# A change to a kernel

A Trainium2 kernel in raw Bass for eight cores. Each change is traced through the code before it is run; then its result is given, and at the end why.

## The reference

~~~python
import jax, jax.numpy as jnp
from jax import lax
import numpy as np
D_MODEL = 2048
BATCH = 16
SEQ = 2048
DEPTH = 1
HEAD_DIM = 128
ATTN_PATTERNS = ((128, 1), (512, 4), (2048, 16))
N_GROUPS = len(ATTN_PATTERNS)
HEADS_PER_GROUP = 4
ATTN_QKV = N_GROUPS * HEADS_PER_GROUP * HEAD_DIM
ATTN_OUT = HEADS_PER_GROUP * HEAD_DIM
BLK = 128
CONV_WIDTH = 1024
CONV_K = 3
MEM_LEN = 256
MEM_HEADS = 4
MEM_HEAD_DIM = 256
MEM_W = MEM_HEADS * MEM_HEAD_DIM
N_BRANCH = 3
EPS = 1e-6
SPLIT_SIZES = (ATTN_QKV, ATTN_QKV, ATTN_QKV, ATTN_OUT,
               CONV_WIDTH, CONV_WIDTH, CONV_WIDTH, CONV_WIDTH,
               MEM_W, MEM_W, N_BRANCH * D_MODEL)
IN_COLS = int(sum(SPLIT_SIZES))
SPLIT_IDX = [int(i) for i in np.cumsum(SPLIT_SIZES)[:-1]]
kernel_name = "hybrid_dilated_attn_shortconv_memory_gated_merge"
def rms_norm(t, g):
    tf = t.astype(jnp.float32)
    y = tf * lax.rsqrt(jnp.mean(tf * tf, axis=-1, keepdims=True) + EPS) * g.astype(jnp.float32)
    return y.astype(t.dtype)
def banded_causal_attn(q, k, v, span):
    N, L, H, E = q.shape
    nb = -(-L // BLK)
    pad = nb * BLK - L
    q = jnp.pad(q, ((0, 0), (0, pad), (0, 0), (0, 0)))
    k = jnp.pad(k, ((0, 0), (BLK, pad), (0, 0), (0, 0)))
    v = jnp.pad(v, ((0, 0), (BLK, pad), (0, 0), (0, 0)))
    qb = q.reshape(N, nb, BLK, H, E)
    def two_blocks(t):
        t = t.reshape(N, nb + 1, BLK, H, E)
        return jnp.concatenate([t[:, :-1], t[:, 1:]], axis=2)
    kb, vb = two_blocks(k), two_blocks(v)
    s = jnp.einsum('nbqhe,nbkhe->nbhqk', qb.astype(jnp.float32), kb.astype(jnp.float32)) * (E ** -0.5)
    qpos = jnp.arange(BLK)[:, None] + BLK
    kpos = jnp.arange(2 * BLK)[None, :]
    rel = qpos - kpos
    band = (rel >= 0) & (rel <= span)
    valid = (jnp.arange(nb)[:, None] * BLK + kpos - BLK) >= 0
    mask = band[None] & valid[:, None, :]
    s = jnp.where(mask[None, :, None], s, -jnp.inf)
    m = jnp.max(s, axis=-1, keepdims=True)
    p = jnp.exp(s - m)
    den = jnp.sum(p, axis=-1, keepdims=True)
    o = jnp.einsum('nbhqk,nbkhe->nbqhe', p / den, vb.astype(jnp.float32))
    lse = (m + jnp.log(den))[..., 0]
    o = o.reshape(N, nb * BLK, H, E)[:, :L]
    lse = lse.transpose(0, 1, 3, 2).reshape(N, nb * BLK, H)[:, :L]
    return o, lse
def dilated_causal_attn(q, k, v, window, dilation):
    B, S, H, E = q.shape
    L = S // dilation
    def to_classes(t):
        return t.reshape(B, L, dilation, H, E).transpose(0, 2, 1, 3, 4).reshape(B * dilation, L, H, E)
    o, lse = banded_causal_attn(to_classes(q), to_classes(k), to_classes(v), window // dilation)
    o = o.reshape(B, dilation, L, H, E).transpose(0, 2, 1, 3, 4).reshape(B, S, H, E)
    lse = lse.reshape(B, dilation, L, H).transpose(0, 2, 1, 3).reshape(B, S, H)
    return o, lse
def setup_inputs(seed: int = 0) -> dict:
    key = jax.random.key(seed)
    ks = jax.random.split(key, 16)
    f32 = jnp.float32
    def w(k, shape, fan_in):
        return jax.random.normal(k, shape, f32) * (fan_in ** -0.5)
    def gain(k, shape):
        return 1.0 + 0.02 * jax.random.normal(k, shape, f32)
    return {
        "x": jax.random.normal(ks[0], (BATCH, SEQ, D_MODEL), f32),
        "mem": jax.random.normal(ks[1], (BATCH, MEM_LEN, D_MODEL), f32),
        "norm_g": gain(ks[2], (D_MODEL,)),
        "mem_norm_g": gain(ks[3], (D_MODEL,)),
        "w_in": w(ks[4], (D_MODEL, IN_COLS), D_MODEL),
        "attn_q_norm": gain(ks[5], (N_GROUPS, HEAD_DIM)),
        "attn_k_norm": gain(ks[6], (N_GROUPS, HEAD_DIM)),
        "conv_w": w(ks[7], (CONV_K, CONV_WIDTH), CONV_K),
        "mem_w_kv": w(ks[8], (D_MODEL, 2 * MEM_W), D_MODEL),
        "mem_q_norm": gain(ks[9], (MEM_HEAD_DIM,)),
        "mem_k_norm": gain(ks[10], (MEM_HEAD_DIM,)),
        "w_br_attn": w(ks[11], (ATTN_OUT, D_MODEL), ATTN_OUT),
        "w_br_conv": w(ks[12], (CONV_WIDTH, D_MODEL), CONV_WIDTH),
        "w_br_mem": w(ks[13], (MEM_W, D_MODEL), MEM_W),
        "w_out": w(ks[14], (D_MODEL, D_MODEL), D_MODEL),
    }
def reference(x, mem, norm_g, mem_norm_g, w_in, attn_q_norm, attn_k_norm, conv_w,
              mem_w_kv, mem_q_norm, mem_k_norm, w_br_attn, w_br_conv, w_br_mem, w_out):
    B, S, D = x.shape
    for _layer in range(DEPTH):
        h = rms_norm(x, norm_g)
        proj = jnp.einsum('bsd,dc->bsc', h, w_in)
        (q, k, v, z_attn, conv_b, conv_c, conv_v, z_conv,
         mem_q, z_mem, gates) = jnp.split(proj, SPLIT_IDX, axis=-1)
        q = q.reshape(B, S, N_GROUPS, HEADS_PER_GROUP, HEAD_DIM)
        k = k.reshape(B, S, N_GROUPS, HEADS_PER_GROUP, HEAD_DIM)
        v = v.reshape(B, S, N_GROUPS, HEADS_PER_GROUP, HEAD_DIM)
        outs, lses = [], []
        for g, (window, dilation) in enumerate(ATTN_PATTERNS):
            qg = rms_norm(q[:, :, g], attn_q_norm[g])
            kg = rms_norm(k[:, :, g], attn_k_norm[g])
            o, lse = dilated_causal_attn(qg, kg, v[:, :, g], window, dilation)
            outs.append(o)
            lses.append(lse)
        alpha = jax.nn.softmax(jnp.stack(lses, axis=0), axis=0)
        a = jnp.sum(alpha[..., None] * jnp.stack(outs, axis=0), axis=0)
        a = a.reshape(B, S, ATTN_OUT).astype(x.dtype) * jax.nn.silu(z_attn)
        u = conv_c * conv_v
        y = sum(conv_w[j] * jnp.pad(u, ((0, 0), (j, 0), (0, 0)))[:, :S] for j in range(CONV_K))
        c = conv_b * y * jax.nn.silu(z_conv)
        mh = rms_norm(mem, mem_norm_g)
        mkv = jnp.einsum('bmd,dc->bmc', mh, mem_w_kv)
        mk, mv = jnp.split(mkv, 2, axis=-1)
        M = mem.shape[1]
        mq = rms_norm(mem_q.reshape(B, S, MEM_HEADS, MEM_HEAD_DIM), mem_q_norm)
        mk = rms_norm(mk.reshape(B, M, MEM_HEADS, MEM_HEAD_DIM), mem_k_norm)
        mv = mv.reshape(B, M, MEM_HEADS, MEM_HEAD_DIM)
        ms = jnp.einsum('bshe,bmhe->bhsm', mq.astype(jnp.float32), mk.astype(jnp.float32)) * (MEM_HEAD_DIM ** -0.5)
        mp = jax.nn.softmax(ms, axis=-1)
        mo = jnp.einsum('bhsm,bmhe->bshe', mp, mv.astype(jnp.float32))
        mo = mo.reshape(B, S, MEM_W).astype(x.dtype) * jax.nn.silu(z_mem)
        gt = jax.nn.sigmoid(gates.astype(jnp.float32).reshape(B, S, N_BRANCH, D)).astype(x.dtype)
        merged = (gt[:, :, 0] * jnp.einsum('bsc,cd->bsd', a, w_br_attn)
                  + gt[:, :, 1] * jnp.einsum('bsc,cd->bsd', c, w_br_conv)
                  + gt[:, :, 2] * jnp.einsum('bsc,cd->bsd', mo, w_br_mem))
        x = x + jnp.einsum('bsd,de->bse', merged, w_out)
    return x
~~~

## The kernel

This version passes the check below. Parts that the changes do not touch are left out, as marked.

~~~python
import contextlib
import numpy as np
import ml_dtypes
import concourse.bass as bass
import concourse.mybir as mybir
from concourse.bass_utils import run_bass_kernel_spmd
F32 = mybir.dt.float32
BF16 = mybir.dt.bfloat16
AF = mybir.ActivationFunctionType
ALU = mybir.AluOpType
S = 2048
D = 2048
NKC = 16
INC = 17408
EPS = 1e-6
NW = 6
DEPTH = NW - 1
C_Q, C_K, C_V, C_ZA = 0, 1536, 3072, 4608
C_CB, C_CC, C_CV, C_CZ = 5120, 6144, 7168, 8192
C_MQ, C_MZ, C_G = 9216, 10240, 11264
DIL = (1, 4, 16)
class _Op:
    __slots__ = ("eng", "fn", "reads", "writes", "is_dma", "token", "pre", "deps", "need_sig", "idx")
class _Chan:
    def __init__(self, sems):
        self.sems = sems
        self.n = 0
def _parts(keys):
    out = []
    for k in keys:
        if isinstance(k, tuple) and k[0] == "bo" and len(k) == 2:
            out.extend(("bo", k[1], c) for c in range(4))
        else:
            out.append(k)
    return tuple(out)
class Prog:
    ENGS = ("pe", "act", "dve", "pool", "sp")
    def __init__(self, dry):
        self.dry = dry
        self.ops = []
    def op(self, eng, fn, reads=(), writes=()):
        if self.dry:
            return
        o = _Op()
        o.eng, o.fn, o.reads, o.writes, o.is_dma = eng, fn, _parts(reads), _parts(writes), False
        o.token = None
        o.pre = None
        self.ops.append(o)
    def dma(self, eng, fn, chan, reads=(), writes=()):
        if self.dry:
            return
        o = _Op()
        o.eng, o.fn, o.reads, o.writes, o.is_dma = eng, fn, _parts(reads), _parts(writes), True
        n = chan.n
        chan.n += 1
        R = len(chan.sems)
        o.token = (chan.sems[n % R], 16 * (n // R + 1))
        o.pre = (chan.sems[n % R], 16 * (n // R)) if n >= R else None
        self.ops.append(o)
    def analyze(self, eng_sems, epoch=4096):
# ... lines 61 to 100 left out
        for o in self.ops:
            if o.need_sig and not o.is_dma:
                n = cnt[o.eng]
                cnt[o.eng] += 1
                sems = eng_sems[o.eng]
                assert n // epoch < len(sems), "not enough engine semaphores"
                o.token = (sems[n // epoch], n % epoch + 1)
        return cnt
    def emit(self, eng_name, eng):
        waited = {}
        for o in self.ops:
            if o.eng != eng_name:
                continue
            toks = [self.ops[d].token for d in o.deps]
            if o.pre is not None:
                toks.append(o.pre)
            for sem, val in toks:
# ... lines 118 to 126 left out
def build(nseq=2, debug=False):
    nc = bass.Bass("TRN2", target_bir_lowering=False)
    def din(name, shape, dt=F32):
        return nc.dram_tensor(name, list(shape), dt, kind="ExternalInput").ap()
# ... lines 131 to 149 left out
    y = nc.dram_tensor("y", [nseq, S, D], F32, kind="ExternalOutput").ap()
    dbg = None
    if debug:
        dbg = nc.dram_tensor("dbg", [128, 36 * 2048], BF16, kind="ExternalOutput").ap()
    def dscr(name, nblk, nk):
        return nc.dram_tensor(name, [nblk, 128, nk, 128], BF16, kind="Internal").ap()
    ws = {
# ... lines 157 to 161 left out
        "out": nc.dram_tensor("ws_out", [16, 128, 4, 512], BF16, kind="Internal").ap(),
    }
    mts = nc.dram_tensor("mts", [4, 128, 16, 512], BF16, kind="Internal").ap()
# ... lines 165 to 174 left out
    with es:
        def sb(name, shape, dt):
            return es.enter_context(nc.sbuf_tensor(name, list(shape), dt))
        hT = sb("hT", [128, 16, 2048], BF16)
        bo = sb("bo", [128, 20, 2048], BF16)
        Db = sb("Db", [128, 4, 2048], BF16)
        wp = sb("wp", [128, NW, 2048], BF16)
        tmp = sb("tmp", [128, 7, 512], F32)
        ub = sb("ub", [128, 2, 514], F32)
# ... lines 184 to 191 left out
        gmq = sb("gmq", [128, 2], F32)
        gmk = sb("gmk", [128, 2], F32)
        cw = sb("cw", [128, 3, 8], F32)
        sml = sb("sml", [128, 16], F32)
        psb = [es.enter_context(nc.psum_tensor("ps%d" % i, [128, 512], F32)) for i in range(8)]
        def sem(name):
            return es.enter_context(nc.semaphore(name))
        eng_sems = {e: [sem("s_%s_%d" % (e, i)) for i in range(6)] for e in ("pe", "act", "dve", "pool")}
        eng_sems["sp"] = []
        ch_w = _Chan([sem("c_w%d" % i) for i in range(NW)])
        ch_cv = _Chan([sem("c_cv%d" % i) for i in range(8)])
        ch_x = _Chan([sem("c_x%d" % i) for i in range(4)])
        ch_st = _Chan([sem("c_st%d" % i) for i in range(4)])
        ch_n = _Chan([sem("c_n%d" % i) for i in range(4)])
        ch_m = _Chan([sem("c_m%d" % i) for i in range(4)])
        ch_c = _Chan([sem("c_c%d" % i) for i in range(4)])
        def emit_all(P, plan):
            ps_idle = list(range(8))
            def ps_alloc():
                assert ps_idle, "all psum banks live"
                return ps_idle.pop(0)
            def ps_free(i):
                assert i not in ps_idle
                ps_idle.append(i)
            def PSB(i):
                return ("ps", i)
            def T(i):
                return tmp[:, i, :]
            def TB(i):
                return tmp[:, i, :].bitcast(BF16)
            def TK(i):
                return ("tmp", i)
            def BO(j, c=None):
                return ("bo", j) if c is None else ("bo", j, c)
            def mm(out, lhsT, rhs, start, stop, reads, writes):
                P.op("pe", lambda e: e.matmul(out, lhsT, rhs, start=start, stop=stop, skip_group_check=True),
                     reads, writes)
            def act(out, in_, func, reads, writes, scale=None, bias=None, accum_out=None):
                kw = {}
                if scale is not None:
                    kw["scale"] = scale
                if bias is not None:
                    kw["bias"] = bias
                if accum_out is not None:
                    kw["accum_out"] = accum_out
                P.op("act", lambda e: e.activation(out=out, in_=in_, func=func, **kw), reads, writes)
            def tt(eng, out, in0, in1, op, reads, writes):
                P.op(eng, lambda e: e.tensor_tensor(out=out, in0=in0, in1=in1, op=op), reads, writes)
            def stt(out, in0, scalar, in1, op0, op1, reads, writes):
                P.op("dve", lambda e: e.scalar_tensor_tensor(out=out, in0=in0, scalar=scalar, in1=in1,
                                                             op0=op0, op1=op1), reads, writes)
            def ts(eng, out, in0, scalar1, op0, reads, writes):
                P.op(eng, lambda e: e.tensor_scalar(out=out, in0=in0, scalar1=scalar1, scalar2=None, op0=op0),
                     reads, writes)
            def cp(eng, out, in_, reads, writes):
                if eng == "act":
                    P.op("act", lambda e: e.activation(out=out, in_=in_, func=AF.Copy), reads, writes)
                else:
                    P.op(eng, lambda e: e.tensor_copy(out=out, in_=in_), reads, writes)
            wst = {"req": [], "issued": 0, "consumed": 0, "conv": 0, "cap": NW, "gate": []}
            CONV_AHEAD = 32
            def w_convert_upto(n):
                paced = wst["cap"] + 3 * max(0, wst["consumed"] - NW) // 2
                while wst["conv"] < min(len(plan), n, paced):
                    for (name, j) in plan[wst["conv"]]:
                        convert(name, j, wst["gate"])
                    wst["conv"] += 1
            def w_issue(n):
                desc = plan[n]
                slot = n % NW
                off = 0
                for (name, j) in desc:
                    nk = wnk[name]
                    dst = wp[:, slot, off * 128:(off + nk) * 128]
                    src = ws[name][j].rearrange("p k c -> p (k c)")
                    P.dma("sp", lambda e, dst=dst, src=src: e.dma_start(out=dst, in_=src), ch_w,
                          reads=[("ws", name, j)], writes=[("w", slot)])
                    off += nk
            def w_prefetch(limit):
                w_convert_upto(limit + CONV_AHEAD - NW)
                while wst["issued"] < min(len(plan), limit):
                    w_issue(wst["issued"])
                    wst["issued"] += 1
            def wget_group(descs, hold=0):
                descs = [tuple(d) for d in descs]
                if P.dry:
                    wst["req"].extend(descs)
                    return [(None, None)] * len(descs)
                n0 = wst["consumed"]
                assert len(descs) <= NW
                for i, d in enumerate(descs):
                    assert plan[n0 + i] == d, (n0 + i, plan[n0 + i], d)
                w_convert_upto(n0 + CONV_AHEAD)
                while wst["issued"] < min(len(plan), n0 + NW - hold):
                    w_issue(wst["issued"])
                    wst["issued"] += 1
                wst["consumed"] += len(descs)
                out = []
                for i in range(len(descs)):
                    slot = (n0 + i) % NW
                    out.append((wp[:, slot, :].rearrange("p (k c) -> p k c", c=128), ("w", slot)))
                return out
            def wget(*desc):
                return wget_group([desc])[0]
            conv_done = set()
            def convert(name, j, gate):
                if (name, j) in conv_done:
                    return
                conv_done.add((name, j))
                dst = ws[name][j]
                src = wsrc[name][j // 4, j % 4] if name == "out" else wsrc[name][j]
                P.dma("pool", lambda e: e.dma_start(out=dst, in_=src), ch_cv, reads=gate, writes=[("ws", name, j)])
            def cdma(dst, src, key):
                P.dma("sp", lambda e: e.dma_start(out=dst, in_=src, allow_slow_non_contiguous=True), ch_c, writes=[key])
            def constants():
                with nc.allow_non_contiguous_dma(reason="tiny const loads"):
                    cdma(gq[:], attn_q_norm.rearrange("g e -> e g"), "gq")
                    cdma(gk[:], attn_k_norm.rearrange("g e -> e g"), "gk")
                    cdma(m01[:], c_m01, "m01")
                    cdma(m2[:], c_m2, "m2")
                    cdma(m0[:], c_m0, "m0")
                    cdma(cw[:], conv_w.rearrange("j (c p) -> p j c", p=128), "cw")
                    cdma(gmq[:], mem_q_norm.rearrange("(e p) -> p e", p=128), "gmq")
                    cdma(gmk[:], mem_k_norm.rearrange("(e p) -> p e", p=128), "gmk")
            if not P.dry:
                cdma(ident[:], c_ident, "ident")
                P.op("dve", lambda e: e.memset(ones[:], 1.0), writes=["ones"])
            def norm_transpose(tiles, xslots, eng, first):
                xs = [bo[:, k:k + 2, :].rearrange("p a b -> p (a b)").bitcast(F32) for k in xslots]
                xk = [[BO(k), BO(k + 1)] for k in xslots]
                order = [i % len(xs) for i in range(len(tiles))]
                if not first:
                    xs.append(Db[:, 2:4, :].rearrange("p a b -> p (a b)").bitcast(F32))
                    xk.append([("mT", k) for k in range(8, 16)])
                    order = [i % 3 for i in range(15)] + [0, 1, 0]
                slot_of = dict(enumerate(order))
                if first:
                    gb, gbk = bo[:, 8:10, :].rearrange("p a b -> p (a b)").bitcast(F32), [BO(8), BO(9)]
                else:
                    gb, gbk = tmp[:, 0:4, :].rearrange("p a b -> p (a b)"), [TK(k) for k in range(4)]
                hb = [Db[:, 0, :], Db[:, 1, :]]
                hbk = [[("mT", k) for k in range(4)], [("mT", k) for k in range(4, 8)]]
                nt = len(tiles)
                chan = ch_n if eng == "pool" else ch_x
                def load(i):
                    src = tiles[i][0]
                    P.dma(eng, lambda e, s3=slot_of[i], src=src: e.dma_start(out=xs[s3], in_=src), chan, writes=xk[slot_of[i]])
                def gain(i):
                    gvec = tiles[i][1]
                    if i == 0 or tiles[i - 1][1] is not gvec:
                        P.dma(eng, lambda e: e.dma_start(out=gb, in_=gvec.partition_broadcast(128)), chan, writes=gbk)
                def stats(i):
                    s3, s = slot_of[i], i % 2
                    ssq = sml[:, s:s + 1]
                    lnv = sml[:, 2 + s:3 + s]
                    rstd = sml[:, 4 + s:5 + s]
                    act(hb[s], xs[s3], AF.Square, xk[s3], hbk[s] + [("ssq", s)], accum_out=ssq)
                    act(lnv, ssq, AF.Ln, [("ssq", s)], [("lnv", s)], scale=1.0 / D, bias=EPS)
                    act(rstd, lnv, AF.Exp, [("lnv", s)], [("rstd", s)], scale=-0.5)
                def scaled(i):
                    s3, s = slot_of[i], i % 2
                    rstd = sml[:, 4 + s:5 + s]
                    stt(hb[s], xs[s3], rstd, gb, ALU.mult, ALU.mult, xk[s3] + gbk + [("rstd", s)], hbk[s])
                def turned(i):
                    s = i % 2
                    dstT, col, dst_keys = tiles[i][2:5]
                    for half in range(2):
                        b_ = ps_alloc()
                        pv = psb[b_][:].bitcast(BF16)
                        for q in range(8):
                            kc = half * 8 + q
                            o_ = pv[:, q * 128:(q + 1) * 128]
                            i_ = hb[s][:, kc * 128:(kc + 1) * 128]
                            P.op("pe", lambda e, o_=o_, i_=i_: e.transpose(o_, i_, ident[:]),
                                 hbk[s] + ["ident"], [PSB(b_)])
                        dst = dstT[:, half * 8:(half + 1) * 8, col:col + 128]
                        srcp = pv.rearrange("p (q t) -> p q t", t=128)
                        cp("act" if half == 0 else "dve", dst, srcp, [], [PSB(b_)] + dst_keys[half])
                        ps_free(b_)
                gain(0)
                for i in range(len(xs)):
                    load(i)
                yield
                for i in range(nt + 1):
                    if i >= 1:
                        turned(i - 1)
                    if first:
                        yield
                    if i < nt:
                        if i:
                            gain(i)
                        stats(i)
                        scaled(i)
                        for k in range(i + 1, nt):
                            if order[k] == order[i]:
                                load(k)
                                break
                    yield
            def HT(*cs):
                return [("hT", half, c) for half in range(2) for c in cs]
            def proj_fm(wv, wk, c):
                b_ = ps_alloc()
                for kc in range(NKC):
                    mm(psb[b_][:], wv[:, kc, :], hT[:, kc, c * 512:(c + 1) * 512], kc == 0, kc == NKC - 1,
                       [wk] + HT(c), [PSB(b_)])
                return b_
            def rms_a(banks, t_sq):
                sqv = TB(t_sq)
                for i, b_ in enumerate(banks):
                    act(sqv[:, i * 512:(i + 1) * 512], psb[b_][:], AF.Square, [], [PSB(b_), TK(t_sq)])
            def rms_b1(banks, t_sq):
                sqv = TB(t_sq)
                n = len(banks)
                sb_ = ps_alloc()
                for i in range(n):
                    mm(psb[sb_][:], ones[:], sqv[:, i * 512:(i + 1) * 512], i == 0, i == n - 1,
                       ["ones", TK(t_sq)], [PSB(sb_)])
                return sb_
            def rms_b2(banks, sb_, gains, outs, out_keys, ndim, t_r, view=None):
                view = view or (lambda a: a)
                act(T(t_r), psb[sb_][:], AF.Ln, [], [PSB(sb_), TK(t_r)], scale=1.0 / ndim, bias=EPS)
                ps_free(sb_)
                act(T(t_r), T(t_r), AF.Exp, [], [TK(t_r)], scale=-0.5)
                for i, b_ in enumerate(banks):
                    stt(outs[i], view(psb[b_][:]), gains[i], view(T(t_r)), ALU.mult, ALU.mult,
                        [TK(t_r)] + gains_keys, [PSB(b_)] + out_keys[i])
                    ps_free(b_)
            pend = []
            def flush_pending():
                todo = pend[:]
                del pend[:]
                for f in todo:
                    f()
            rr = {"n": 0}
            def qk_chunk(wv, wk, c, gain, dst, out_key):
                out, view = dst
                b_ = proj_fm(wv, wk, c)
                flush_pending()
                k = rr["n"] % 2
                rr["n"] += 1
                t_sq, t_r = (0, 1) if k == 0 else (5, 4)
                rms_a([b_], t_sq)
                def fin():
                    sb_ = rms_b1([b_], t_sq)
                    rms_b2([b_], sb_, [gain], [out], [out_key], 128, t_r, view)
                pend.append(fin)
            gains_keys = ["gq", "gk", "gmq", "gmk"]
            def silu_exp(zb, t):
                act(T(t), psb[zb][:], AF.Exp, [], [PSB(zb), TK(t)], scale=-1.0)
                act(T(t), T(t), AF.Ln, [], [TK(t)], bias=1.0)
                act(T(t), T(t), AF.Exp, [], [TK(t)], scale=-1.0)
            ykeys = []
            MK = [("mT", k) for k in range(4)]
            MV = [("mT", k) for k in range(4, 8)]
            def memrows(si):
                if si == 0:
                    return bo[:, 10:12, :].rearrange("p a b -> p (a b)").rearrange("p (k t) -> p k t", t=256), [BO(10), BO(11)]
                return (Db[:, 2:4, :].rearrange("p a b -> p (a b)").rearrange("p (k t) -> p k t", t=256),
                        [("mT", k) for k in range(8, 16)])
            def norms(si, xslots, eng):
                mhT, MH = memrows(si)
                tiles = [(x[si, i * 128:(i + 1) * 128, :], norm_g, hT, i * 128, [[("hT", 0, i // 4)], [("hT", 1, i // 4)]])
                         for i in range(16)]
                tiles += [(mem[si, i * 128:(i + 1) * 128, :], mem_norm_g, mhT, i * 128, [MH, MH]) for i in range(2)]
                return norm_transpose(tiles, xslots, eng, si == 0)
            for si in range(nseq):
# ... lines 458 to 508 left out
                def convw(j):
                    return wget_group([[("in", (cb_ + j * 128) // 128)] for cb_ in (C_CZ, C_CB, C_CC, C_CV)])
                def conv_block(j, wts):
                    (wZ, kZ), (wB, kB), (wC, kC), (wV, kV) = wts
                    for c in range(4):
# ... lines 514 to 520 left out
                        ps_free(bZ)
                        yield
                        bB = proj_fm(wB, kB, c)
                        tt("dve", T(3), psb[bB][:], T(3), ALU.mult, [], [PSB(bB), TK(3)])
                        ps_free(bB)
                        yield
                        bC = proj_fm(wC, kC, c)
                        cp("act", u[:, 2:514], psb[bC][:], [], [PSB(bC), uk])
                        ps_free(bC)
                        yield
                        bV = proj_fm(wV, kV, c)
                        tt("dve", u[:, 2:514], psb[bV][:], u[:, 2:514], ALU.mult, [], [PSB(bV), uk])
# ... lines 533 to 538 left out
                        tt("pool", bo[:, 4 + j, c * 512:(c + 1) * 512], T(2), T(3), ALU.mult, [TK(2), TK(3)],
                           [BO(4 + j)])
                        yield
                sqt, mqt = Db[:, 2, 0:1024], Db[:, 2, 1024:2048]
                pts = [Db[:, 3, 0:1024], Db[:, 3, 1024:2048]]
                MSQ, MMQ = [("mT", 8), ("mT", 9)], [("mT", 10), ("mT", 11)]
                MP = [[("mT", 12), ("mT", 13)], [("mT", 14), ("mT", 15)]]
                def mem_q(u):
                    qb = []
                    for e in range(2):
                        qb.append(proj_fm(u["wq"][e][0], u["wq"][e][1], u["c"]))
                        act(sqt[:, e * 512:(e + 1) * 512], psb[qb[e]][:], AF.Square, [], [PSB(qb[e])] + MSQ)
                    u["qb"] = qb
                def mem_rms(u):
                    sb_ = ps_alloc()
                    for e in range(2):
                        mm(psb[sb_][:], ones[:], sqt[:, e * 512:(e + 1) * 512], e == 0, e == 1, ["ones"] + MSQ,
                           [PSB(sb_)])
                    rms_b2(u["qb"], sb_, [gmq[:, 0:1], gmq[:, 1:2]], [mqt[:, 0:512], mqt[:, 512:1024]],
                           [MMQ, MMQ], 256, 0)
                def mem_scores(u):
                    mh = u["mh"]
                    pk, pT = MP[u["n"] % 2], pts[u["n"] % 2]
                    stb = [ps_alloc(), ps_alloc()]
                    for mt in range(2):
                        for e in range(2):
                            mm(psb[stb[mt]][:], mkT[:, mh * 2 + e, mt * 128:(mt + 1) * 128],
                               mqt[:, e * 512:(e + 1) * 512], e == 0, e == 1, MK + MMQ, [PSB(stb[mt])])
                    for mt in range(2):
                        act(pT[:, mt * 512:(mt + 1) * 512], psb[stb[mt]][:], AF.Exp, [], [PSB(stb[mt])] + pk,
                            scale=256 ** -0.5)
                        ps_free(stb[mt])
# ... lines 571 to 580 left out
                            mm(psb[mob[e]][:], mv[:, mt, mh * 256 + e * 128:mh * 256 + (e + 1) * 128],
                               pT[:, mt * 512:(mt + 1) * 512], mt == 0, mt == 1, MV + pk, [PSB(mob[e])])
                    act(T(1), psb[dnb][:], AF.Ln, [], [PSB(dnb), TK(1)])
                    ps_free(dnb)
                    u["mob"] = mob
                def mem_z(u):
                    u["zb"] = []
                    for e in range(2):
                        zb = proj_fm(u["wz"][e][0], u["wz"][e][1], u["c"])
                        u["zb"].append(zb)
                        act(T(2 + e), psb[zb][:], AF.Exp, [], [PSB(zb), TK(2 + e)], scale=-1.0)
                        act(T(2 + e), T(2 + e), AF.Ln, [], [TK(2 + e)], bias=1.0)
                def mem_gate(u):
                    mh, c = u["mh"], u["c"]
                    cs = slice(c * 512, (c + 1) * 512)
                    for e in range(2):
                        t = 2 + e
                        tt("dve", T(t), T(t), T(1), ALU.add, [TK(1)], [TK(t)])
                        act(T(t), T(t), AF.Exp, [], [TK(t)], scale=-1.0)
                    for e in range(2):
                        t, zb, mb = 2 + e, u["zb"][e], u["mob"][e]
                        tt("dve", T(t), psb[zb][:], T(t), ALU.mult, [], [PSB(zb), TK(t)])
                        ps_free(zb)
                        tt("dve", bo[:, 12 + mh * 2 + e, cs], psb[mb][:], T(t), ALU.mult, [TK(t)],
                           [PSB(mb), BO(12 + mh * 2 + e)])
                        ps_free(mb)
                def mem_wq(mh, hold):
                    return wget_group([[("in", (C_MQ + mh * 256 + e * 128) // 128)] for e in range(2)], hold=hold)
                MEMSTEPS = (((mem_keys, 0), (mem_keys, 1)), ((mem_keys, 2), (mem_keys, 3), (mem_vals, 0)),
                            ((mem_vals, 1),))
                def qk_dst(g, which, row, c):
                    if g == 0:
                        if which:
                            return row[:, c * 512:(c + 1) * 512], None
                        v = row[:, c * 512:(c + 1) * 512].rearrange("p (r i) -> p i r", r=4)
                        return v, lambda a: a.rearrange("p (i r) -> p i r", r=4)
                    d = DIL[g]
                    v = row.rearrange("p (r i) -> p i r", r=d)[:, c * 512 // d:(c + 1) * 512 // d, :]
                    return v, lambda a: a.rearrange("p (i r) -> p i r", r=d)
                for h in range(4):
                    if si == 0 and h:
                        for f_, k_ in MEMSTEPS[h - 1]:
                            f_(k_)
                    qT = [bo[:, 12 + g, :] for g in range(3)]
                    kT = [bo[:, 15 + g, :] for g in range(3)]
                    Vt = [v_.rearrange("p (j e) -> p j e", e=128) for v_ in (bo[:, 18, :], bo[:, 19, :], Db[:, 2, :])]
                    VK = [[BO(18)], [BO(19)], [("mT", k_) for k_ in range(8, 12)]]
                    szc = Db[:, 3, :]
                    ZK = [("mT", k_) for k_ in range(12, 16)]
                    if si == 0 and h == 0:
                        wqk = wget_group([[("in", (cb_ + g * 512) // 128)] for g in range(3) for cb_ in (C_Q, C_K)],
                                         hold=NW)
                        if not P.dry:
                            nrm = norms(0, (0, 2, 4, 6), "sp")
                            next(nrm)
                            constants()
                            for i in range(4):
                                next(nrm)
                                next(nrm)
                                w_prefetch(i + 1)
                            next(nrm)
                            for c in range(4):
                                wst["gate"] = [("hT", 1, c)]
                                wst["cap"] = NW + 1 + 3 * c
                                w_convert_upto(CONV_AHEAD)
                                for i, (wv, wk) in enumerate(wqk):
                                    g, which = i // 2, i % 2
                                    qk_chunk(wv, wk, c, (gq, gk)[which][:, g:g + 1],
                                             qk_dst(g, which, (qT, kT)[which][g], c),
                                             [BO((12, 15)[which] + g)])
                                    if c == 0:
                                        w_prefetch(min(NW, i + 5))
                                    if c == 3:
                                        w_prefetch(NW + i + 1)
                                    if 0 < i < 5:
                                        next(nrm, None)
                                    if i < 4:
                                        next(nrm, None)
                    for g in range(3):
                        for which, cbase, dst, gn, gkey in ((0, C_Q, qT[g], gq, "gq"), (1, C_K, kT[g], gk, "gk")):
                            if si == 0 and h == 0:
                                continue
                            wv, wk = wget(("in", (cbase + g * 512 + h * 128) // 128))
                            if P.dry:
                                continue
                            for c in range(4):
                                qk_chunk(wv, wk, c, gn[:, g:g + 1], qk_dst(g, which, dst, c),
                                         [BO((12 if which == 0 else 15) + g)])
                        wv, wk = wget(("in", (C_V + g * 512 + h * 128) // 128))
                        if P.dry:
                            continue
                        d = DIL[g]
                        nbg_ = 16 // d
                        for jg in range(4):
                            b_ = ps_alloc()
                            for jj in range(4):
                                j = jg * 4 + jj
                                r, blk = j // nbg_, j % nbg_
                                st = blk * 128 * d + r
                                for kc in range(NKC):
                                    mm(psb[b_][:, jj * 128:(jj + 1) * 128], hT[:, kc, st:st + 127 * d + 1:d],
                                       wv[:, kc, :], jj == 0 and kc == 0, jj == 3 and kc == NKC - 1,
                                       [wk] + HT(*((jg,) if d == 1 else (jj,) if d == 4 else range(4))), [PSB(b_)])
                            flush_pending()
                            cp("act" if jg % 2 == 0 else "dve", Vt[g][:, jg * 4:(jg + 1) * 4, :],
                               psb[b_][:].rearrange("p (j e) -> p j e", e=128), [], [PSB(b_)] + VK[g])
                            ps_free(b_)
                    wv, wk = wget(("in", (C_ZA + h * 128) // 128))
                    if P.dry:
                        convw(2 * h)
                        convw(2 * h + 1)
                        if h == 3:
                            mem_wq(0, 4)
                        continue
                    for c in range(4):
                        b_ = proj_fm(wv, wk, c)
                        flush_pending()
                        silu_exp(b_, 2 + c % 2)
                        tt("dve", szc[:, c * 512:(c + 1) * 512], psb[b_][:], T(2 + c % 2), ALU.mult, [TK(2 + c % 2)],
                           [PSB(b_)] + ZK)
                        ps_free(b_)
                    P2 = [TB(6)[:, 0:1024], pc[:]]
                    P2K = [TK(6), "pc"]
                    def as_blocks(v):
                        return v.rearrange("p (b r i) -> p b r i", r=4, i=32)
                    def fronts2():
                        out = []
                        for i in range(4):
                            sc = [(j * 128, 128, kT[2][:, r * 128:(r + 1) * 128], qT[2][:, r * 128:(r + 1) * 128])
                                  for j, r in enumerate(range(4 * i, 4 * i + 4))]
                            out.append((sc, P2[i // 2][:, (i % 2) * 512:(i % 2) * 512 + 512], P2K[i // 2], m2[:], "m2", 2))
                        return out
                    def by_class(b, r0, n):
                        return b[:, r0 * 128:(r0 + n) * 128]
                    def by_block(b, b0, n):
                        return b.rearrange("p (r b i) -> p b r i", r=4, b=4)[:, b0:b0 + n]
                    def back2(c):
                        vals, sums = [], []
                        for half in range(2):
                            pv3 = P2[half].rearrange("p (r q) -> p r q", q=128)[:, :, c * 32:(c + 1) * 32]
                            for j in range(8):
                                r = half * 8 + j
                                pos = slice(r % 4 * 128 + r // 4, (r % 4 + 1) * 128, 4)
                                vals.append((lambda b, pos=pos: b[:, pos], Vt[2][:, r, :], pv3[:, j, :], P2K[half]))
                                sums.append((lambda b, pos=pos: b[:, pos], pv3[:, j, :], P2K[half]))
                        return vals, sums, 2
                    def job0(c, p_, pv_, key):
                        b0 = 4 * c + 2 * p_
                        K = lambda b: kT[0][:, b * 128:(b + 1) * 128]
                        Q = lambda b, n: by_block(qT[0][:, c * 512:(c + 1) * 512], b - 4 * c, n)
                        B = lambda b, n: lambda a: by_block(a, b, n)
# ... lines 732 to 764 left out
                    for f_ in fronts2():
                        fronts.append(f_)
                        backs.append(None)
                    for c in range(4):
                        for kind in range(4):
                            slot_ = (0, 5, 1)[len(fronts) % 3]
                            pv_ = TB(slot_)[:, 0:512]
                            sc, bk = (job0 if kind < 2 else job1)(c, kind % 2, pv_, TK(slot_))
# ... lines 773 to 778 left out
                    def job_front(idx):
                        sc, pv_, key, mask, mkey, g_ = fronts[idx]
                        sb_ = ps_alloc()
                        for ti, (o_, n_, ka, qa) in enumerate(sc):
                            o4 = psb[sb_][:, o_:o_ + n_]
                            mm(as_blocks(o4) if g_ == 0 else o4, ka, qa, ti == 0, ti == len(sc) - 1,
                               [BO(12 + g_), BO(15 + g_)], [PSB(sb_)])
                        act(pv_, psb[sb_][:], AF.Exp, [], [PSB(sb_), key], scale=128 ** -0.5)
                        ps_free(sb_)
                        tt("dve", pv_, pv_, mask, ALU.mult, [mkey], [key])
                    def job_back(idx):
                        if backs[idx] is None:
                            return
                        c, parts, opens, closes = backs[idx]
# ... lines 793 to 795 left out
                        for pi, (vals, sums, g_) in enumerate(parts):
                            first, last = opens and pi == 0, closes and pi == len(parts) - 1
                            for i, (pos, va, rhs, key) in enumerate(vals):
                                mm(pos(psb[numb][:]), va, rhs, first and i == 0, last and i == len(vals) - 1,
                                   [key] + VK[g_], [PSB(numb)])
                            for i, (pos, rhs, key) in enumerate(sums):
                                mm(pos(psb[denb][:]), ones[:], rhs, first and i == 0, last and i == len(sums) - 1,
                                   [key, "ones"], [PSB(denb)])
                        if closes:
# ... lines 805 to 814 left out
                    NJ = len(fronts)
                    def attention():
                        for idx in range(NJ + 2):
                            if idx < NJ:
                                job_front(idx)
                            if idx >= 2:
                                job_back(idx - 2)
                            yield
                    steps = attention()
                    for j in (2 * h, 2 * h + 1):
# ... lines 825 to 827 left out
                        for n_, _ in enumerate(conv_block(j, wc)):
                            next(steps, None)
                            if j == 7 and n_ == 10:
                                prev = {"n": 0, "mh": 0, "c": 0, "wq": wqs}
# ... lines 832 to 863 left out
                if debug and si == 0 and not P.dry:
                    P.dma("sp", lambda e: e.dma_start(out=dbg[:, 0:16 * 2048], in_=hT[:].rearrange("p a b -> p (a b)")),
                          ch_st, reads=HT(0, 1, 2, 3), writes=["dbg0"])
                    P.dma("sp", lambda e: e.dma_start(out=dbg[:, 16 * 2048:36 * 2048],
# ... lines 868 to 871 left out
                def mt_store(dc, c):
                    r = (dc * 4 + c) % 16
                    P.dma("sp", lambda e, r=r, c=c, dc=dc: e.dma_start(out=mts[c][:, dc, :], in_=mT[:, r, :]),
                          ch_m, reads=[("mT", r)], writes=[("mts", c)])
                def mt_load(c):
                    P.dma("sp", lambda e, c=c: e.dma_start(out=bo[:, 0:16, c * 512:(c + 1) * 512], in_=mts[c]),
                          ch_m, reads=[("mts", c)], writes=[BO(j, c) for j in range(16)])
                for dc in range(16):
                    n0 = wst["consumed"]
                    wts = wget_group([[("in", (C_G + br * 2048 + dc * 128) // 128)] for br in range(3)]
                                     + [[("ba", dc), ("bc", dc)], [("bm", dc)]])
# ... lines 883 to 885 left out
                    for c in range(4):
                        cs = slice(c * 512, (c + 1) * 512)
                        gb_ = []
                        for br in range(3):
                            gb_.append(proj_fm(wts[br][0], wts[br][1], c))
                            if c == 3:
                                w_prefetch(n0 + br + 1 + NW)
                        while late:
                            late.pop(0)()
# ... lines 895 to 900 left out
                        if c == 3:
                            w_prefetch(n0 + 4 + NW)
                        for k in range(8):
                            mm(psb[ab[2]][:], wM[:, k, :], bo[:, 12 + k, cs], k == 0, k == 7, [kM, BO(12 + k, c)],
                               [PSB(ab[2])])
                        if c == 3:
                            w_prefetch(n0 + 5 + NW)
                        for br in range(3):
                            act(T(br), psb[gb_[br]][:], AF.Sigmoid, [], [PSB(gb_[br]), TK(br)])
# ... lines 910 to 921 left out
                XR = [(T(k), TK(k)) for k in (4, 5, 6)]
                XR += [(pc[:].bitcast(F32), "pc"), (ub[:, 0, 0:512], ("ub", 0)), (ub[:, 1, 0:512], ("ub", 1))]
                def xload(n):
                    nbk, t = groups[n]
                    xt, xk = XR[n % 6]
                    P.dma("sp", lambda e, xt=xt, rows=slice(t * 128, (t + 1) * 128),
                          cols=slice(nbk * 512, (nbk + 1) * 512), si=si: e.dma_start(out=xt, in_=x[si, rows, cols]),
                          ch_x, writes=[xk])
# ... lines 930 to 935 left out
                EDGES = [(0, 1)] + [(t,) for t in range(2, 13)] + [(13, 14, 15)]
                for nbk in range(4):
                    n0 = wst["consumed"]
                    wo = wget_group([[("out", nbk * 4 + q)] for q in range(4)])
                    if P.dry:
# ... lines 941 to 943 left out
                    for seg in EDGES:
                        obs = [ps_alloc() for _ in seg]
                        for q in range(4):
# ... lines 947 to 952 left out
                            if seg[-1] == 15:
                                w_prefetch(n0 + q + 1 + NW)
                        for t, ob in zip(seg, obs):
                            n = nbk * 16 + t
# ... lines 957 to 959 left out
                            P.dma("sp", lambda e, xt=xt, rows=slice(t * 128, (t + 1) * 128),
                                  cols=slice(nbk * 512, (nbk + 1) * 512), si=si: e.dma_start(out=y[si, rows, cols],
                                                                                             in_=xt),
                                  ch_st, reads=[xk], writes=[("y", len(ykeys))])
                            ykeys.append(("y", len(ykeys)))
                            if n + 4 < 64:
                                xload(n + 4)
                            if n == 1:
                                mt_load(3)
                            if n % 3 == 0 and n != 3:
                                next(nxt, None)
                for _ in nxt:
                    pass
            if not P.dry:
                P.op("sp", lambda e: e.nop(), reads=ykeys + ["dbg0", "dbg1"], writes=[])
            return wst["req"]
        plan = emit_all(Prog(dry=True), None)
        P = Prog(dry=False)
        emit_all(P, plan)
# ... lines 979 to 981 left out
            def _(e):
                P.emit("pe", e)
            @block.scalar
            def _(e):
                P.emit("act", e)
            @block.vector
            def _(e):
                P.emit("dve", e)
            @block.gpsimd
            def _(e):
                P.emit("pool", e)
            @block.sync
            def _(e):
                P.emit("sp", e)
    return nc
def _consts():
    bf = ml_dtypes.bfloat16
    k = np.arange(128)[:, None]
    q = np.arange(128)[None, :]
    prev = (k >= q).astype(np.float32)
    cur = (k <= q).astype(np.float32)
# ... lines 1003 to 1012 left out
_WNAMES = ("norm_g", "mem_norm_g", "w_in", "attn_q_norm", "attn_k_norm", "conv_w", "mem_w_kv",
           "mem_q_norm", "mem_k_norm", "w_br_attn", "w_br_conv", "w_br_mem", "w_out")
def kernel(**inputs):
# ... lines 1016 to 1018 left out
    B = x.shape[0]
# ... lines 1020 to 1032 left out
~~~

## The check

Each version is built for the chip and then run in the instruction-level simulator with its race detector on. The run must end, and the outputs must be finite and agree with the reference within bounds. A version can fail by a data race, a semaphore race, a deadlock, NaN or inf, wrong values, a read of memory that it has not written, or a refusal by the build. The simulator fills memory that was never written with NaN and refuses most reads of bytes that still belong to an earlier tile.

## Change 1, to the kernel above

~~~diff
--- before.py
+++ after.py
@@ -248,7 +248,7 @@
                     P.op("act", lambda e: e.activation(out=out, in_=in_, func=AF.Copy), reads, writes)
                 else:
                     P.op(eng, lambda e: e.tensor_copy(out=out, in_=in_), reads, writes)
-            wst = {"req": [], "issued": 0, "consumed": 0, "conv": 0, "cap": NW, "gate": []}
+            wst = {"req": [], "issued": 0, "consumed": 0, "conv": 0, "cap": 3, "gate": []}
             CONV_AHEAD = 32
             def w_convert_upto(n):
                 paced = wst["cap"] + 3 * max(0, wst["consumed"] - NW) // 2
@@ -368,24 +368,36 @@
                         srcp = pv.rearrange("p (q t) -> p q t", t=128)
                         cp("act" if half == 0 else "dve", dst, srcp, [], [PSB(b_)] + dst_keys[half])
                         ps_free(b_)
+                def prepared(i):
+                    if i:
+                        gain(i)
+                    stats(i)
+                    scaled(i)
+                    for k in range(i + 1, nt):
+                        if order[k] == order[i]:
+                            load(k)
+                            break
+                load(0)
                 gain(0)
-                for i in range(len(xs)):
+                for i in range(1, len(xs)):
                     load(i)
                 yield
+                if first:
+                    for i in range(0, nt, 4):
+                        n = min(4, nt - i)
+                        for k in range(n + 2):
+                            if k >= 2:
+                                turned(i + k - 2)
+                                yield
+                            if k < n:
+                                prepared(i + k)
+                                yield
+                    return
                 for i in range(nt + 1):
                     if i >= 1:
                         turned(i - 1)
-                    if first:
-                        yield
                     if i < nt:
-                        if i:
-                            gain(i)
-                        stats(i)
-                        scaled(i)
-                        for k in range(i + 1, nt):
-                            if order[k] == order[i]:
-                                load(k)
-                                break
+                        prepared(i)
                     yield
             def HT(*cs):
                 return [("hT", half, c) for half in range(2) for c in cs]
@@ -637,11 +649,12 @@
                             for i in range(4):
                                 next(nrm)
                                 next(nrm)
+                                wst["gate"] = [("hT", 1, 0)]
+                                wst["cap"] = 3 + i
                                 w_prefetch(i + 1)
-                            next(nrm)
                             for c in range(4):
                                 wst["gate"] = [("hT", 1, c)]
-                                wst["cap"] = NW + 1 + 3 * c
+                                wst["cap"] = NW + (0, 1, 3, 5)[c]
                                 w_convert_upto(CONV_AHEAD)
                                 for i, (wv, wk) in enumerate(wqk):
                                     g, which = i // 2, i % 2
@@ -652,9 +665,7 @@
                                         w_prefetch(min(NW, i + 5))
                                     if c == 3:
                                         w_prefetch(NW + i + 1)
-                                    if 0 < i < 5:
-                                        next(nrm, None)
-                                    if i < 4:
+                                    for _ in range((1, 1, 2, 2, 1, 1)[i]):
                                         next(nrm, None)
                     for g in range(3):
                         for which, cbase, dst, gn, gkey in ((0, C_Q, qT[g], gq, "gq"), (1, C_K, kT[g], gk, "gk")):
~~~

### Trace

**Step 1. The hunks.**
- Hunk 1: `wst["cap"]` starts at 3 instead of `NW` = 6. It bounds how many plan entries `w_convert_upto` converts into the `ws` DRAM scratch.
- Hunk 2: `norm_transpose` gains `prepared(i)`, emits `load(0)` before `gain(0)`, and for `first` runs groups of four tiles. It touches `xs` slots (bo 0-7), `gb` (bo 8-9), `hb` (Db 0-1), `sml`, `hT`, and `ch_x`/`ch_n`.
- Hunk 3: the warm-up loop sets `gate` to `("hT", 1, 0)` and `cap = 3 + i`. One `next(nrm)` is gone. The cap per c becomes `NW + (0, 1, 3, 5)[c]`, formerly `NW + 1 + 3 * c`.
- Hunk 4: generator steps per weight become `(1, 1, 2, 2, 1, 1)[i]`, which sums to 8 per c.

**Step 2. Does the new generator still produce each hT chunk before it is projected?**
`nt` = 18. The first yield follows the loads. Group 0 (n = 4) yields after prepared 0, prepared 1, turned 0, prepared 2, turned 1, prepared 3, turned 2, turned 3: eight yields.
The caller takes one `next`, then 4 x 2 = 8, so tiles 0-3 are turned before c = 0 and hT columns 0-511 are written.
During c = 0 eight steps run group 1 (tiles 4-7), which c = 1 needs. Likewise c = 1 runs tiles 8-11 and c = 2 runs tiles 12-15. Group 4 (n = 2) has four yields: prepared 16, prepared 17, turned 16, turned 17. They run in c = 3, and the further calls are `next(nrm, None)`, so exhaustion raises nothing.
The eight `next(nrm)` calls without a default lie well inside the 37 yields. Every chunk has its writer in program order.

**Step 3. Does the two-deep `hb` ring survive having two tiles prepared ahead?**
`s = i % 2`. At k = 2, `turned(i)` is emitted before `prepared(i + 2)`, which reuses the slot. At the group edge, prepared 4 (slot 0) follows turned 2, and prepared 5 (slot 1) follows turned 3. `ssq`, `lnv` and `rstd` are consumed inside the same `prepared`. No slot is overwritten in program order before its reader; the keys `hbk[s]` appear on all of these operations.

**Step 4. Loads, gain, and the non-first path.**
For `first`, `order[i] = i % 4`. `prepared(0)` loads tile 4 into slot 0 after `scaled(0)`; `prepared(13)` loads tile 17 into slot 1; from 14 on nothing matches. The gain reload occurs at i = 16, after `scaled(15)`, under `gbk`.
Swapping `load(0)` and `gain(0)` changes which of the four channel semaphores each uses, but `o.token` and `o.pre` are computed from `n` at emission, so each semaphore still waits for its own previous DMA. The Trainium skill's DMA page asks for one semaphore per in-flight slot, and `pre` gives that.
For non-first, `turned(i - 1)` followed by `prepared(i)` is the old body in the same order. This hunk closes.

**Step 5. Is each weight block converted before `w_issue` reads it in warm-up?**
`w_issue(n)` emits an SP DMA with `reads=[("ws", name, j)]`. That read only makes sense if `convert` was emitted earlier, so `conv` must exceed n.
The `wqk` group has six entries and `hold=NW`: `w_convert_upto(32)` with paced = 3 + 0 gives conv = 3; nothing is issued; consumed becomes 6.
Loop i = 0..3: paced = 3 + i + `3 * max(0, 6 - 6) // 2` = 3, 4, 5, 6. `w_prefetch(i + 1)` issues entries 0, 1, 2, 3, so conv stays ahead.
The gate key has its final writer (turned 3) only by i = 3; the gate is a delay, and an early key gives the conversion an earlier dependency.
c = 0: cap 6, conv 6; limits `min(6, i + 5)` = 5, 6, 6, ... issue entries 4 and 5. Covered exactly.

**Step 6. The same question at c = 3, with the last cap.**
c = 1: cap 7, conv 7. c = 2: cap 9, conv 9. Neither issues anything new, as issued is 6.
c = 3: cap = 6 + 5 = 11. `w_convert_upto(32)` gives conv = min(32, 11) = 11, that is entries 0 to 10.
`w_prefetch(NW + i + 1)` has limits 7, 8, 9, 10, 11, 12. At i = 5 the limit is 12: `w_convert_upto(38)` has paced = 11 + 0, since consumed is still 6, so conv stays at 11. Then `while wst["issued"] < min(len(plan), limit)` calls `w_issue(11)`.
Entry 11 has not been converted. Formerly the cap was 6 + 1 + 9 = 16, which covered it.

**Step 7. Could entry 11 be a block already converted under an earlier entry?**
Plan order: 0-5 are Q/K for head 0. The Q/K `wget` is skipped by `continue` there, so 6-8 are V of the three groups and 9 is ZA. `convw(0)` then gives 10 = CZ, 11 = CB, 12 = CC, 13 = CV.
Entry 11 is `("in", 40)`, first requested here. The only printed writer of `ws` is `convert`, called only by `w_convert_upto`.
Lines 458 to 508 are left out, but the absolute limits `i + 1` and `NW + i + 1` fit only a plan starting with `wqk`.

**Step 8. How far does it spread?**
The V wget at n0 = 6 converts up to 11 again, with its issue limit at 12. At n0 = 7 paced = 11 + 3 // 2 = 12, while the issue limit is 13: `w_issue(12)` follows with conv = 12, so entry 12 is also unconverted. At n0 = 8 paced = 14 and the limit is 14, so the shortfall ends.
The body of `analyze` is partly left out. A read with no earlier writer has no producer to wait for, and the convert of entry 11 comes later in program order. Slot 11 % 6 = 5 therefore receives bytes of `ws["in"][40]` that nothing wrote. `conv_block` uses them as `wB`, and no later reload of that plan entry occurs.

**Step 9. Weighing.**
The regrouped norm closes. The pacing does not: conv 11 against issue limit 12 is fixed by emission order and holds on every schedule. The source is an `Internal` DRAM tensor, filled with NaN while unwritten, so the read of never-written memory should be met first and NaN in the conv branch would be its consequence. A race against the later convert ranks lower, since it depends on the unseen part of `analyze`. The forecast is a read of unwritten memory.

Verdict before the run: it reads memory that it has not written, or goes out of bounds (chance of passing: 4 in 100).

### Result

The version produced NaN or inf.

~~~text
NonfiniteError: ws_in has 262144 nan elements, 100%
~~~

## Trying a fix

Steps 6 and 8 found it: the 262144 NaN elements in `ws_in` are one 128 x 16 x 128 block, read whole before `convert`. The last cap must be at least 12, one more than `NW + 5`: 12 covers entry 11 now and entry 12 at n0 = 7, where 12 + 1 = 13.

~~~diff
--- before.py
+++ after.py
@@ -655,5 +655,5 @@
                             for c in range(4):
                                 wst["gate"] = [("hT", 1, c)]
-                                wst["cap"] = NW + (0, 1, 3, 5)[c]
+                                wst["cap"] = NW + (0, 1, 3, 6)[c]
                                 w_convert_upto(CONV_AHEAD)
                                 for i, (wv, wk) in enumerate(wqk):
~~~

At c = 3 both counts are 12. For n0 = 7 they are 13 and 13, for n0 = 8 they are 15 and 14, and conversion then gains three entries per two consumed while the issue limit gains two. The extra conversion waits for `hT` chunk 3 and, through `pre`, for the previous DMA on its own channel semaphore, both earlier in program order, so no cycle arises. The regrouped norm keeps its writer order. The remaining risk is a fault in the left-out lines that the NaN stop hid. Chance of passing: 91 in 100.

The patched version passed the check.

The run confirms that the last cap was the fault and that 12 closes it, though not on a chip. The patch cures the fault: every printed `w_issue` now follows its entry's `convert`. It gives up one entry of the change's pacing, from `c == 3` on, since the later printed calls count up from the same cap. `w_issue` still has no test against `conv`, so an assertion there is the other place to mend. The regrouped norm was not tested alone.

## Why change 1 failed

The rule comes from the code: a block must be converted before it is issued. `w_issue` has no test of `conv`, and a read emitted before its only writer has no earlier writer to wait for, so only the pacing cap keeps the order. The old cap, `NW + 1 + 3 * c` = 16 at `c == 3`, protected the passing kernel.

A chip would be harmed (not run): `w_issue(11)` is never repeated, and the printed code gives its load no earlier writer to wait for, so the convolution's `wB` would hold whatever the scratch held.

The trace in hindsight. The forecast named the right fault but not the form of the report: step 9 and the verdict expected a refusal for a read of unwritten memory, with NaN in the conv branch only as its consequence, and the run reported NaN, in `ws_in` itself. Step 6 holds: conv 11 against limit 12. One count is false. Step 2 says "The eight `next(nrm)` calls without a default"; there are nine, the one before `constants()` plus 2 × 4, still well inside the 37 yields. Step 8's second shortfall, entry 12 issued with conv 12, holds too; the patched version does not have it. Steps 7 and 8 rested partly on left-out lines, 458 to 508 and the body of `analyze`; the result settles that a whole unwritten "in" block was read, and does not say which entry. Entry 11, `("in", 40)`, is likely, being issued first.

To carry over. When a change retunes a pacing cap that runs ahead of a prefetch, compute both limits at every call, the last one of the warm-up and the first wgets after it included, and check that nothing is issued before its converted count covers it.
